# A change to a kernel

A Trainium2 kernel in raw Bass for eight cores. Each change is traced through the code before it is run; then its result is given, and at the end why.

## The inputs

From the reference program:

~~~python
D_MODEL = 1024
BATCH = 8
SEQ = 2048
DEPTH = 2
DEC_BATCH = 128
DEC_SEQ = 1
PAST_LEN = 16384
PAGE_SIZE = 128
N_MIXERS = 2
N_LAYERS_A = (DEPTH + 1) // 2
N_LAYERS_B = DEPTH // 2
D_FF = 2816
CONV_A_WIDTH = 31
CONV_B_WIDTH = 3
RMS_EPS = 1e-6
LN_EPS = 1e-5
FFN_RES_WEIGHT = 0.5
kernel_name = "hybrid_conformer_shortconv_decoder_step"
def setup_inputs(seed: int = 0) -> dict:
    key = jax.random.key(seed)
    ks = iter(jax.random.split(key, 32))
    f32 = jnp.float32
    D = D_MODEL
    def nrm(shape, scale):
        return jax.random.normal(next(ks), shape, f32) * scale
    def gain(shape):
        return 1.0 + 0.02 * jax.random.normal(next(ks), shape, f32)
    return {
        "x_prompt": nrm((BATCH, SEQ, D), 1.0),
        "x_sample": nrm((DEC_BATCH, DEC_SEQ, D), 1.0),
        "state_conv_a": nrm((N_LAYERS_A, DEC_BATCH, CONV_A_WIDTH - 1, D), 1.0),
        "state_conv_b": nrm((N_LAYERS_B, DEC_BATCH, CONV_B_WIDTH - 1, D), 1.0),
        "ffn1_norm": gain((DEPTH, D)),
        "ffn1_w_gate": nrm((DEPTH, D, D_FF), D ** -0.5),
        "ffn1_w_up": nrm((DEPTH, D, D_FF), D ** -0.5),
        "ffn1_w_down": nrm((DEPTH, D_FF, D), D_FF ** -0.5),
        "mix_norm": gain((DEPTH, D)),
        "ffn2_norm": gain((DEPTH, D)),
        "ffn2_w_gate": nrm((DEPTH, D, D_FF), D ** -0.5),
        "ffn2_w_up": nrm((DEPTH, D, D_FF), D ** -0.5),
        "ffn2_w_down": nrm((DEPTH, D_FF, D), D_FF ** -0.5),
        "final_norm": gain((D,)),
        "a_w_pw1": nrm((N_LAYERS_A, D, 2 * D), D ** -0.5),
        "a_b_pw1": nrm((N_LAYERS_A, 2 * D), 0.02),
        "a_w_dw": nrm((N_LAYERS_A, CONV_A_WIDTH, D), CONV_A_WIDTH ** -0.5),
        "a_b_dw": nrm((N_LAYERS_A, D), 0.02),
        "a_ln_g": gain((N_LAYERS_A, D)),
        "a_ln_b": nrm((N_LAYERS_A, D), 0.02),
        "a_w_pw2": nrm((N_LAYERS_A, D, D), D ** -0.5),
        "a_b_pw2": nrm((N_LAYERS_A, D), 0.02),
        "b_w_in": nrm((N_LAYERS_B, D, 3 * D), D ** -0.5),
        "b_w_conv": nrm((N_LAYERS_B, CONV_B_WIDTH, D), CONV_B_WIDTH ** -0.5),
        "b_w_out": nrm((N_LAYERS_B, D, D), D ** -0.5),
    }
~~~

## The kernel

This version passes the check below. Parts that the changes do not touch are left out, as marked.

~~~python
import collections
import contextlib
import numpy as np
import concourse.bass as bass
import concourse.mybir as mybir
from concourse.bass_utils import run_bass_kernel_spmd
F32 = mybir.dt.float32
BF16 = mybir.dt.bfloat16
U8 = mybir.dt.uint8
I16 = mybir.dt.int16
U32 = mybir.dt.uint32
AF = mybir.ActivationFunctionType
# ... lines 13 to 15 left out
D = 1024
DFF = 2816
SEQ = 2048
NSAMP = 16
TT = SEQ + NSAMP
KC = 8
CA_W = 31
CB_W = 3
TILES = [(0, 412), (412, 412), (824, 412), (1236, 412), (1648, 416)]
NT = len(TILES)
# ... lines 26 to 28 left out
FFN_GROUPS = [(0, 6), (6, 8), (14, 8)]
# ... lines 30 to 45 left out
NCONST = 416
PH = 4
PW = SEQ // PH
JTAPS = [9, 9, 8, 8]
JOFF = [0, 9, 18, 26]
NTAP = 34
VPAD = 8
VW = VPAD + PW
NG = D // 32
DG_SLOTS = 3
NSLOT = 6
SLOT_ELEMS = 2048
HB_W = 2080
O_X = 0
O_XN = O_X + KC * TT * 4
O_HB = O_XN + KC * TT * 2
O_WR = O_HB + KC * HB_W * 2
O_CONST = O_WR + NSLOT * SLOT_ELEMS * 2
O_WQP = O_CONST + NCONST * 4
O_MASK = O_WQP + NG * NTAP * 4
O_ONES = O_MASK + 64
O_ST = O_ONES + 256
O_RS = O_ST + 4096
O_SQ = O_RS + 4096
O_S = O_SQ + 8192
O_CB = O_S
O_DG = O_CB + 16384
O_SM = O_DG + DG_SLOTS * 4 * 9 * 32 * 2
O_VLAST = O_SM
# ... lines 75 to 78 left out
O_CSB = O_TS + 128
O_QS = O_CSB + 512
# ... lines 81 to 87 stand in the diff
NORMAL_ORDER = [(jj, ti) for jj in range(2) for ti in range(NT)]
FIRST_ORDER = [(0, 0), (0, 1), (1, 0), (1, 1), (0, 2), (1, 2), (0, 3), (1, 3), (0, 4), (1, 4)]
# ... lines 90 to 94 left out
NORM_GAIN = [C_FFN1N[0], C_MIXN[0], C_FFN2N[0], C_FFN1N[1], C_MIXN[1], C_FFN2N[1], C_FINN]
# ... lines 96 to 99 left out
    def __init__(self, by, name, step=1):
        self.by = by
        self.name = name
        self.step = step
        self.value = {}
        self.place = {}
    def bind(self, handle, clock):
        self.handle = handle
        self.total = 0
        self.clock = clock
    def up(self, *key):
        self.total += self.step
        self.clock[self.by] = self.clock.get(self.by, 0) + self.step
        assert self.value.setdefault(key, self.total) == self.total, (self.name, key)
        self.place[key] = self.clock[self.by]
        return self.handle, self.step
    def at(self, *key):
        return self, self.value.get(key, self.step), self.place.get(key, self.step)
class Waits:
    def __init__(self):
        self.covered = {}
    def new(self, *marks):
        out = []
        for mark in marks:
            if mark is None:
                continue
            sig, value, place = mark
            if self.covered.get(sig.by, 0) < place:
                self.covered[sig.by] = place
                out.append((sig.handle, value))
        return out
    def must(self, mark):
        sig, value, place = mark
        self.covered[sig.by] = max(self.covered.get(sig.by, 0), place)
        return sig.handle, value
def weight_units():
    def ffn(f):
        for j0, n in FFN_GROUPS:
# ... lines 138 to 150 left out
    for cp in range(4):
        for kind in "chb":
            yield "bin", kind, cp
    for mp in range(4):
        yield "bout", mp
    yield from ffn(3)
# ... lines 157 to 171 stand in the diff
        self.next_stat ^= 1
        return b
# ... lines 174 to 177 left out
    def queue_norm(self, n, ti, rest=0):
        self.later.append((n, ti, -1))
        for _ in range(rest):
# ... lines 181 to 225 left out
    def products(self, f, j, ti):
        yield from self.need(ti)
        item = f, j, ti, self.bank(), self.bank()
        yield ("products",) + item
# ... lines 230 to 238 stand in the diff
        yield "in_squares", 1
        item0 = yield from self.products(0, 0, 0)
        yield from self.warm(8)
        yield from self.norm_in(1, (0, 6))
        item1 = yield from self.products(0, 1, 0)
# ... lines 244 to 250 left out
        for i, (j, ti) in enumerate(order):
            item = yield from self.products(0, j, ti)
# ... lines 253 to 260 left out
                    yield "square", 0, tt, c
            yield from self.pump(8 if i == 15 else 4)
# ... lines 263 to 269 stand in the diff
            for m in range(KC):
                yield (kind,) + key + (m, ti, self.bank())
# ... lines 272 to 276 left out
                elif 0 < ti < NT - 1 and m == 2:
                    self.queue_norm(nxt, ti - 1, 2)
# ... lines 279 to 303 stand in the diff
    def ln_vector(self, q, c):
# ... lines 305 to 312 left out
        elif c in (5, 7):
            yield "z_mean", i0 + (4 if c == 5 else 6)
        elif c in (6, 8):
# ... lines 316 to 319 left out
        elif c in (3, 4, 6, 8):
            yield "z_silu", q * KC + {3: 0, 4: 2, 6: 4, 8: 6}[c]
    def mixer_a(self):
# ... lines 323 to 327 left out
        for cp in range(4):
            for it, (cc, ti) in enumerate(FIRST_ORDER if cp == 0 else NORMAL_ORDER):
                c = cp * 2 + cc
                yield from self.need(ti)
                yield "pw1", c, ti, self.bank(), self.bank(), self.st()
                yield from self.pump(3, hold=cp == 0 and it < 3)
                if ti == NT - 1:
                    yield "sample_conv", c
                    yield "relay_in", c
# ... lines 337 to 344 stand in the diff
        for i, (q, c) in enumerate(CONV_ITEMS):
# ... lines 346 to 395 left out
        tail_squares = {3: (0, 1), 4: (2, 3), 5: (4,), 6: (5, 6), 7: (7,)}
# ... lines 397 to 403 stand in the diff
                yield "pw2_update", ti, m, b
                todo = [(ti, m)]
                if ti == 1:
                    todo = [(0, c) for c in range(KC)] if m == 0 else [(1, c) for c in tail_squares.get(m, ())]
# ... lines 408 to 418 left out
    def in_proj(self, kind, c, ti):
# ... lines 420 to 424 left out
        for ti in range(NT):
            b = yield from self.in_proj("b", c, ti)
            yield "y", c, ti, b
    def mixer_b(self):
        yield ("b_start",)
        for cp in range(KC // 2):
# ... lines 431 to 433 left out
            for c, ti in order:
                bc = yield from self.in_proj("c", c, ti)
# ... lines 436 to 452 left out
        yield from self.tiled_final_stage("bout", BOUT_UPDATE, ())
# ... lines 454 to 459 left out
    for step in Order().whole():
# ... lines 461 to 465 left out
SLOT, FOLLOWS = ring_slots()
# ... lines 467 to 472 left out
def emit(nc, signals):
    def din(name, shape):
        return nc.dram_tensor(name, list(shape), F32, kind="ExternalInput").ap()
    def dout(name, shape):
        return nc.dram_tensor(name, list(shape), F32, kind="ExternalOutput").ap()
    xT = din("xT", [D, TT])
    consts = din("consts", [128, NCONST])
    wq = din("wq", [128, NG * NTAP])
# ... lines 481 to 493 left out
    nap = dout("nap", [D, 30])
    nas = dout("nas", [D, NSAMP * 30])
    nbp = dout("nbp", [D, 2])
    nbs = dout("nbs", [D, NSAMP * 2])
# ... lines 498 to 505 left out
    psum = es.enter_context(nc.psum_tensor("ps", [128, 8, 512], F32))
    def view(off, shape, dt):
        isz = 4 if dt in (F32, U32) else 2
        n = int(np.prod(shape))
        v = arena[:, off:off + n * isz].bitcast(dt)
        if len(shape) == 2:
            return v.rearrange("p (a b) -> p a b", a=shape[0])
        if len(shape) == 3:
            return v.rearrange("p (a b c) -> p a b c", a=shape[0], b=shape[1])
        return v
    X = view(O_X, [KC, TT], F32)
    XN = view(O_XN, [KC, TT], BF16)
    HB = view(O_HB, [KC, HB_W], BF16)
    WR = view(O_WR, [NSLOT, SLOT_ELEMS], BF16)
    CONST = view(O_CONST, [NCONST], F32)
    ONES = view(O_ONES, [128], BF16)
    ST = view(O_ST, [2, 512], F32)
# ... lines 523 to 528 stand in the diff
    ACCB3 = view(O_RS + 3072, [512], BF16)
    ACCB = view(O_ACCB, [512], BF16)
    CB = view(O_CB, [KC, 512], F32)
    WQP = view(O_WQP, [NG, NTAP], U32)
    WQP16 = view(O_WQP, [NG * NTAP, 2], BF16)
    WQF = view(O_DG, [NG * NTAP], F32)
    MASK32 = view(O_MASK, [16], U32)
    MASK16 = view(O_MASK, [32], I16)
    DGW = view(O_DG, [DG_SLOTS * 4, 9, 32], BF16)
# ... lines 538 to 540 left out
    VLAST = view(O_VLAST, [KC, 8, PH], F32)
# ... lines 542 to 553 left out
    UBL = view(O_SB + 1024, [KC, 2], F32)
    SBO = view(O_SB + 1088, [KC, NSAMP * 2], F32)
# ... lines 556 to 561 left out
    CBB = XN[:, 0:4, 1536:2048]
    CQ = XN[:, 4:8, 1536:2048]
    MV = view(O_SQ + 4096, [2, 512], F32)
# ... lines 565 to 570 stand in the diff
    def signal(by, name, step=1):
        sig = signals.setdefault(name, Signal(by, name, step))
        sig.bind(es.enter_context(nc.semaphore(name)), clock)
        return sig
    def landing(name):
        return signal(name, name, 16)
    consts_in = landing("consts_in")
    taps_in = landing("taps_in")
    x_in = {(ti, j): landing("x_in%d_%d" % (ti, j)) for ti in range(NT) for j in range(X_PIECES[ti])}
    half_in = [landing("half_in%d" % v) for v in range(2)]
    unit_in = [landing("unit_in%d" % s) for s in range(NSLOT)]
    sa_in = [landing("sa_in%d" % s) for s in range(2)]
    sb_in = landing("sb_in")
    relay_out = [landing("relay_out%d" % c) for c in range(KC)]
    relay_in = [landing("relay_in%d" % c) for c in range(KC)]
    nas_out = landing("nas_out")
    stored = landing("stored")
# ... lines 588 to 593 stand in the diff
    convolved = signal("pe", "convolved")
    ln_summed = signal("pe", "ln_summed")
    sample_summed = signal("pe", "sample_summed")
# ... lines 597 to 608 stand in the diff
    mean_squared = signal("act", "mean_squared")
    ln_silued = signal("act", "ln_silued")
    c_copied = signal("act", "c_copied")
    last_u = signal("act", "last_u")
    tap2_done = signal("act", "tap2_done")
# ... lines 614 to 619 stand in the diff
    taps_cast = signal("dve", "taps_cast")
    taps_built = signal("dve", "taps_built")
# ... lines 622 to 629 left out
    sample_short = signal("dve", "sample_short")
    y_made = signal("dve", "y_made")
# ... lines 632 to 637 stand in the diff
    def slot_view(u):
        rows = dict(FFN_GROUPS)[u[2]] if len(u) == 4 else KC
        return WR[:, SLOT[u], 0:rows * 256].rearrange("p (a b) -> p a b", a=rows)
# ... lines 641 to 662 left out
        for upd, after in NORM_AFTER_UPDATE.items():
# ... lines 664 to 667 left out
        t0, w = TILES[ti]
# ... lines 669 to 704 left out
    def prompt_part(ti):
        return TILES[ti][1] if ti < NT - 1 else LASTP
    def tensor(e):
# ... lines 708 to 719 stand in the diff
                mm.then_inc(*done)
        def xn_terms(unit, half, n, ti, first):
            t0, w = TILES[ti]
            wv = slot_view(unit)
            return [(wv[:, k, half * 128:half * 128 + 128], XN[:, k, t0:t0 + w],
                     (first if k == 0 else []) + [applied.at(n, ti, k)]) for k in range(KC)]
        def unit_mark(unit, half=1):
            if unit in UNITS[0:2] and half == 0:
                return half_in[UNITS.index(unit)].at(0)
            return unit_in[SLOT[unit]].at(unit)
        for x in new(ones_set.at(0)):
            e.wait_ge(*x)
        for what, *a in Order().whole():
# ... lines 733 to 748 left out
            elif what == "warm":
# ... lines 750 to 753 left out
                for j in range(n):
                    mm = e.matmul(psum[:, b, 0:w], ONES, ONES[:, 0:1].broadcast_to([128, w]), start=True, stop=True)
                mm.then_inc(*warmed.up(warmed.total))
                freed[b] = warmed.at(warmed.total - 1)
            elif what == "products":
                f, j, ti, bg, bu = a
                w = TILES[ti][1]
                ug, uu = (f, "gate", j - j % 2), (f, "up", j - j % 2)
                group(bg, w, xn_terms(ug, j % 2, FFN_NORM[f], ti, [unit_mark(ug, j % 2), freed.get(bg)]), None)
# ... lines 763 to 775 stand in the diff
            elif what == "norm_sum":
                n, ti, bank = a
                w = TILES[ti][1]
# ... lines 779 to 793 left out
            elif what == "pw1":
                c, ti, ba, bg, s = a
                w = TILES[ti][1]
                ua, ug = ("pw1", "a", c // 2), ("pw1", "g", c // 2)
# ... lines 798 to 841 left out
            elif what == "pw2":
# ... lines 843 to 845 left out
                wv = slot_view(unit)
                first = [freed.get(b)] + [ln_silued.at("samples") if q == PH else ln_silued.at(q * KC + KC - 1) for q in PW2_NEEDS[ti]]
# ... lines 848 to 851 left out
            elif what == "in_proj":
                kind, c, ti, b = a
# ... lines 854 to 861 left out
            elif what == "bout":
# ... lines 863 to 865 left out
                wv = slot_view(unit)
                first = [freed.get(b), y_made.at(KC - 1, ti, "tile" if ti < NT - 1 else "samples"), unit_mark(unit)]
# ... lines 868 to 870 left out
    def scalar(e):
        waits = Waits()
        new, must = waits.new, waits.must
        st_freed = [None, None]
        roots_free = None
        squares_read = None
        after_a = None
# ... lines 878 to 883 stand in the diff
                (ti,) = a
                t0, w = TILES[ti]
# ... lines 886 to 888 left out
                for j in range(X_PIECES[ti]):
                    e.activation(out=SQ[:, j * n:(j + 1) * n, 0:w], in_=X[:, j * n:(j + 1) * n, t0:t0 + w], func=AF.Square)._wait_ge(
                        *must(x_in[ti, j].at(0))).then_inc(*in_squared.up(ti, j))
                squares_read = in_summed.at(ti)
            elif what == "square":
# ... lines 894 to 913 left out
                if m == (KC - 3 if split_norm(n, ti) else KC - 1):
                    tile_added = added.at(n, ti, m)
# ... lines 916 to 947 left out
            elif what == "norm_apply":
                n, ti, c, bank = a
                t0, w = TILES[ti]
                if split_norm(n, ti) and c == 5:
                    for x in new(applied.at(n, ti, c)):
                        e.wait_ge(*x)
                    e.dma_start(out=ydst[:, c - 1:c + 1, t0:t0 + w], in_=X[:, c - 1:c + 1, t0:t0 + w]).then_inc(*stored.up("y", ti, c))
                if split_norm(n, ti) and c == KC - 1:
# ... lines 956 to 958 left out
                    e.dma_start(out=ydst[:, c - 1:c + 1, t0:t0 + w], in_=X[:, c - 1:c + 1, t0:t0 + w]).then_inc(*stored.up("y", ti, c))
            elif what == "gate":
                f, j, ti, bg, bu, s = a
                w = TILES[ti][1]
                for x in new(st_freed[s]):
                    e.wait_ge(*x)
# ... lines 965 to 970 stand in the diff
                for x in new(st_freed[s]):
                    e.wait_ge(*x)
                e.activation(out=ST[:, s, 0:w], in_=psum[:, bg, 0:w], func=AF.Sigmoid, bias=ccol(C_BPW1 + 8 + c), scale=1.0)._wait_ge(
                    *must(pw1ed.at(c, ti))).then_inc(*sigmoided.up(c, ti))
                st_freed[s] = v_made.at(c, ti, "tile" if ti == 0 else "samples" if ti == NT - 1 else "last")
            elif what == "sample_conv":
                (c,) = a
                sl = c % 2
                e.activation(out=SO[:, :, 0:29], in_=SA[:, sl, :, 1:30], func=AF.Copy)._wait_ge(
                    *must(sample_conved.at(c, 1))).then_inc(*state_shifted.up(c, 0))
                e.activation(out=SO[:, :, 29], in_=VS[:, c, :], func=AF.Copy)._wait_ge(
# ... lines 982 to 991 left out
            elif what in ("ln_mean_square", "sample_mean_square"):
                key, w, s1b = (a[0], PW, ln_banks(a[0])[0]) if what == "ln_mean_square" else ("samples", NSAMP, a[0][0])
# ... lines 994 to 998 left out
            elif what in ("ln_root", "sample_root"):
                key, w, s2b = (a[0], PW, ln_banks(a[0])[1]) if what == "ln_root" else ("samples", NSAMP, a[0][1])
# ... lines 1001 to 1051 left out
    def vector(e):
        waits = Waits()
        new, must = waits.new, waits.must
# ... lines 1055 to 1057 left out
        for what, *a in Order().whole():
            if what == "in_squares":
                squares_read = in_summed.at(a[0])
            elif what == "norm_apply":
# ... lines 1062 to 1068 left out
                if split_norm(n, ti):
                    both = psum[:, bank[0]:bank[1] + 1:bank[1] - bank[0], 0:w // 2]
                    of_x = X[:, c, t0:t0 + w].rearrange("p (h t) -> p h t", h=2)
                    for h0, h1 in ((0, 1), (1, 2)) if c == 2 else ((0, 2),):
                        done = e.scalar_tensor_tensor(out=of_x[:, h0:h1, :], in0=of_x[:, h0:h1, :], scalar=ccol(NORM_GAIN[n] + c),
                                                      in1=both[:, h0:h1, :], op0=ALU.mult, op1=ALU.mult)._wait_ge(
                            *must(rooted.at("rms", n, ti, h1 - 1)))
                    done.then_inc(*applied.up(n, ti, c))
                    continue
                e.scalar_tensor_tensor(out=dst[:, c, t0:t0 + w], in0=X[:, c, t0:t0 + w], scalar=ccol(NORM_GAIN[n] + c),
                                       in1=root_of(n, ti, bank), op0=ALU.mult, op1=ALU.mult)._wait_ge(
                    *must(rooted.at("rms", n, ti))).then_inc(*applied.up(n, ti, c))
            elif what == "gate":
                f, j, ti, bg, bu, s = a
                t0, w = TILES[ti]
# ... lines 1084 to 1089 stand in the diff
                upd = FFN_FIRST_UPDATE[f] + gi
                for x in new(x_before(upd, m, ti)):
                    e.wait_ge(*x)
                if split_norm(NORM_AFTER_UPDATE.get(upd), ti) and m == KC - 1:
                    for h, cols in enumerate(halves(ti)):
                        xh = X[:, m, t0 + cols.start:t0 + cols.stop]
                        e.scalar_tensor_tensor(out=xh, in0=psum[:, b, cols], scalar=0.5, in1=xh, op0=ALU.mult, op1=ALU.add)._wait_ge(
                            *must(downed.at(f, gi, m, ti))).then_inc(*last_updated.up(h))
                    continue
                e.scalar_tensor_tensor(out=X[:, m, t0:t0 + w], in0=psum[:, b, 0:w], scalar=0.5, in1=X[:, m, t0:t0 + w],
                                       op0=ALU.mult, op1=ALU.add)._wait_ge(
                    *must(downed.at(f, gi, m, ti))).then_inc(*updated.up(upd, m, ti))
# ... lines 1102 to 1219 left out
            elif what == "y":
# ... lines 1221 to 1225 left out
                e.tensor_tensor(out=HB[:, c, t0:t0 + wp], in0=t_of(c)[:, t0:t0 + wp], in1=psum[:, b, 0:wp], op=ALU.mult)._wait_ge(
                    *must(projected.at("b", c, ti))).then_inc(*y_made.up(c, ti, "tile"))
                if ti == NT - 1:
                    for x in new(sample_short.at(c, 1)):
                        e.wait_ge(*x)
                    e.tensor_tensor(out=HB[:, c, t0 + wp:t0 + w], in0=TSS[:, c, :], in1=psum[:, b, wp:w],
                                    op=ALU.mult).then_inc(*y_made.up(c, ti, "samples"))
            elif what == "bout":
                m, ti, b = a
                t0, w = TILES[ti]
                for x in new(x_before(BOUT_UPDATE, m, ti)):
                    e.wait_ge(*x)
                e.tensor_tensor(out=X[:, m, t0:t0 + w], in0=psum[:, b, 0:w], in1=X[:, m, t0:t0 + w], op=ALU.add)._wait_ge(
# ... lines 1239 to 1249 stand in the diff
            e.wait_ge(*x)
        for half in range(2):
            if half:
                load_x(e, 1)
            for v in range(2):
                c0 = half * 128
                e.dma_start(out=slot_view(UNITS[v])[:, :, c0:c0 + 128], in_=unit_source(UNITS[v])[:, :, c0:c0 + 128]).then_inc(
                    *(unit_in[v].up(UNITS[v]) if half else half_in[v].up(0)))
        for ti in range(2, NT):
# ... lines 1259 to 1261 left out
        for what, *a in Order().whole():
            if what == "square":
# ... lines 1264 to 1273 left out
                last = m == (KC - 3 if split_norm(n, ti) else KC - 1)
                acc = ring[:, 0, :]
                mine = ring[:, 1 + i % nr, :]
                other = ring[:, 1 + (i - 1) % nr, :] if m == 1 else acc
# ... lines 1278 to 1283 left out
                if last:
                    tile_added = added.at(n, ti, m)
            elif what == "norm_apply":
                n, ti, c, bank = a
                if on_pool(n, ti, c):
# ... lines 1289 to 1291 left out
                    e.tensor_tensor(out=X[:, c, t0:t0 + w], in0=X[:, c, t0:t0 + w], in1=pool_root(ti),
                                    op=ALU.mult).then_inc(*pool_applied.up(n, ti, c))
# ... lines 1294 to 1296 left out
            elif what == "refill":
                unit, last = a
                if unit in FOLLOWS:
# ... lines 1300 to 1305 stand in the diff
                for x in new(evicted.at(i), ln_read[r]):
                    e.wait_ge(*x)
                if i % 2 == 1:
                    e.tensor_tensor(out=CBB[:, r, :], in0=cslot(i - 1), in1=cslot(i), op=ALU.add)
                e.tensor_tensor(out=CQ[:, r, :], in0=cslot(i), in1=cslot(i), op=ALU.mult).then_inc(*ln_squared.up(i))
                ln_read[r] = ln_summed.at(i)
            elif what == "sample_squares":
# ... lines 1313 to 1315 left out
                e.tensor_tensor(out=CQ_S, in0=CSB, in1=CSB, op=ALU.mult).then_inc(*sample_squared.up(0))
    def sync(e):
        waits = Waits()
# ... lines 1319 to 1329 stand in the diff
                c, ti, ba, bg, s = a
                if ti == NT - 1:
# ... lines 1332 to 1334 left out
            elif what == "sample_conv":
# ... lines 1336 to 1338 left out
                e.dma_start(out=nas[c * 128:(c + 1) * 128, :], in_=SO.rearrange("p s k -> p (s k)")).then_inc(*nas_out.up(c))
# ... lines 1340 to 1351 left out
            elif what == "nap":
                for x in new(v_made.at(KC - 1, NT - 1, "last")):
                    e.wait_ge(*x)
                e.dma_start(out=nap.rearrange("(c p) k -> p c k", p=128),
                            in_=VLAST.rearrange("p c t q -> p c (t q)")[:, :, 2:32]).then_inc(*stored.up("nap"))
            elif what == "b_start":
                for x in new(downed.at(2, 2, KC - 1, NT - 1)):
                    e.wait_ge(*x)
                e.dma_start(out=SBI, in_=sB.rearrange("(c p) s -> p c s", p=128)).then_inc(*sb_in.up(0))
            elif what == "b_states_out":
                for x in new(last_u.at(KC - 1, 0)):
                    e.wait_ge(*x)
                e.dma_start(out=nbp.rearrange("(c p) k -> p c k", p=128), in_=UBL).then_inc(*stored.up("nbp"))
                for x in new(last_u.at(KC - 1, 1)):
                    e.wait_ge(*x)
                e.dma_start(out=nbs.rearrange("(c p) s -> p c s", p=128), in_=SBO).then_inc(*stored.up("nbs"))
            elif what == "norm_apply":
                n, ti, c, bank = a
                t0, w = TILES[ti]
                if split_norm(n, ti) and c >= KC - 2:
                    for x in new(applied.at(n, ti, c)):
                        e.wait_ge(*x)
                    e.dma_start(out=ydst[:, c, t0:t0 + w], in_=X[:, c, t0:t0 + w]).then_inc(*stored.up("y", ti, c))
                elif n == FINAL and c % 2 == 1 and not (ti == NT - 1 and c in (1, 5)):
                    for x in new((pool_applied if on_pool(n, ti, c) else applied).at(n, ti, c)):
                        e.wait_ge(*x)
                    e.dma_start(out=ydst[:, c - 1:c + 1, t0:t0 + w], in_=X[:, c - 1:c + 1, t0:t0 + w]).then_inc(*stored.up("y", ti, c))
        e.wait_ge(stored.handle, max(stored.value.values()))
        e.wait_ge(nas_out.handle, max(nas_out.value.values()))
    with nc.Block() as block:
        block.tensor(tensor)
        block.scalar(scalar)
        block.vector(vector)
# ... lines 1385 to 1477 left out
~~~

## The check

Each version is built for the chip and then run in the instruction-level simulator with its race detector on. The run must end, and the outputs must be finite and agree with the reference within bounds. A version can fail by a data race, a semaphore race, a deadlock, NaN or inf, wrong values, a read of memory that it has not written, or a refusal by the build. The simulator fills memory that was never written with NaN and refuses most reads of bytes that still belong to an earlier tile. The race detector takes semaphore waits and drains, with what follows from them, as order. Queue order serves between TensorE's matmuls and transposes, except in the row-tile case below; on another engine it does not order a compute instruction's write after an earlier compute instruction's read, whatever the distance. It also counts as data races, when nothing orders them, two engines on one PSUM bank and 32-partition quadrant, reads included; two matmuls from different row tiles of one tiling mode into one bank and quadrant; and two Pool instructions in which different Q7 cores both read or both write the same 16 partitions, the cores being counted from each operand's start partition. A wait on an engine's compute instruction covers its earlier compute instructions. Most reads of SBUF or PSUM bytes last written under another tensor's name are refused, padding included.

## Change 1, to the kernel above

~~~diff
--- before.py
+++ after.py
@@ -81,7 +81,11 @@
 O_U = O_S
 O_T = O_U + 16384
 O_SB = O_T + 8192
-O_ACCB = max(O_SB + 4096, O_QS + 512)
+NPAIR = 2
+TW = TILES[0][1]
+O_TSUM = O_S
+O_WSUM = O_TSUM + NPAIR * 3 * 4 * TW * 2
+O_ACCB = max(O_SB + 4096, O_QS + 512, O_WSUM + 12 * 1024)
 ARENA = O_ACCB + 1024
 X_PIECES = [4, 2, 2, 1, 1]
 SUM_AT = 3
@@ -157,15 +161,18 @@
 UNITS = list(weight_units())
 class Order:
     def __init__(self):
-        self.next_bank = 0
-        self.nbanks = 6
+        self.use_banks(6)
         self.next_stat = 0
+        self.next_set = 0
+        self.sum_set = {}
         self.next_st = 0
         self.later = collections.deque()
         self.sum_bank = {}
+    def use_banks(self, n):
+        self.banks = collections.deque(range(n))
     def bank(self):
-        b = self.next_bank
-        self.next_bank = (b + 1) % self.nbanks
+        b = self.banks.popleft()
+        self.banks.append(b)
         return b
     def stat(self):
         b = 6 + self.next_stat
@@ -230,9 +237,9 @@
         return item
     def gate(self, item):
         yield ("gate",) + item + (self.st(),)
-    def pair_done(self, f, j, ti):
-        yield "refill", (f, "gate", j - j % 2), ("products", f, j, ti)
-        yield "refill", (f, "up", j - j % 2), ("products", f, j, ti)
+    def pair_done(self, f, j, last):
+        yield "refill", (f, "gate", j - j % 2), last
+        yield "refill", (f, "up", j - j % 2), last
     def first_group(self):
         yield "in_squares", 0
         yield from self.norm_in(0, (5, 2, 2, 6))
@@ -263,7 +270,7 @@
             if i in sums:
                 self.queue_norm(0, sums[i])
             if (j, ti) in ((1, 4), (3, 4), (5, 4)):
-                yield from self.pair_done(0, j, ti)
+                yield from self.pair_done(0, j, ("products", 0, j, ti))
     def tiled_final_stage(self, kind, upd, key):
         nxt = NORM_AFTER_UPDATE[upd]
         for ti in range(NT):
@@ -279,25 +286,94 @@
                 elif ti == NT - 1 and m == 1:
                     self.queue_norm(nxt, ti - 1, 1)
         self.queue_norm(nxt, NT - 1)
+    def weight_sums(self, f, j):
+        self.sum_set[f, j] = self.next_set
+        self.next_set ^= 1
+        yield "weight_sums", f, j, self.sum_set[f, j]
+    def seven_products(self, f, j, p):
+        ga, gb, ua, ub, gc, uc = [self.banks.popleft() for _ in range(6)]
+        self.banks.extend((gb, ub, ga, gc, ua, uc))
+        g = "gate", (ga, gb, gc)
+        u = "up", (ua, ub, uc)
+        key = f, j, p, self.sum_set[f, j]
+        yield ("seven", 1) + g + key
+        yield ("first_copy",) + g + key
+        yield ("seven", 2) + g + key
+        yield ("sum11",) + g + key
+        yield ("seven", 1) + u + key
+        yield ("first_copy",) + u + key
+        yield ("seven", 2) + u + key
+        yield ("sum11",) + u + key
+        yield ("quarter", 0, 0, gb, ub, 0) + key
+        yield ("seven", 6) + g + key
+        yield ("second_copy",) + g + key
+        yield ("seven", 5) + g + key
+        yield ("seven", 6) + u + key
+        yield ("second_copy",) + u + key
+        yield ("seven", 7) + g + key
+        yield ("third_copy",) + g + key
+        yield ("sum22",) + g + key
+        yield ("seven", 5) + u + key
+        yield ("seven", 7) + u + key
+        yield ("third_copy",) + u + key
+        yield ("sum22",) + u + key
+        yield ("quarter", 1, 1, gb, ub, 1) + key
+        yield ("seven", 4) + g + key
+        yield ("quarter_silu", 1, 0, ga, ua, 0) + key
+        yield ("seven", 3) + g + key
+        yield ("sum12",) + g + key
+        yield ("quarter_silu", 0, 1, gc, uc, 1) + key
+        yield ("seven", 4) + u + key
+        yield ("quarter_gate", 1, 0, ga, ua, 0) + key
+        yield ("seven", 3) + u + key
+        yield ("sum12",) + u + key
+        yield ("quarter_gate", 0, 1, gc, uc, 1) + key
     def ffn(self, f, hold=3):
         rate = 4 if f == 1 else 2
         for gi, (j0, n) in enumerate(FFN_GROUPS):
             if f == 0 and gi == 0:
                 yield from self.first_group()
-            else:
-                for jp in range(0, n, 2):
-                    for it, (jj, ti) in enumerate(FIRST_ORDER if gi == 0 and jp == 0 else NORMAL_ORDER):
-                        item = yield from self.products(f, j0 + jp + jj, ti)
+            for j in range(j0, j0 + n, 2):
+                if f == 0 and gi == 0:
+                    continue
+                if j + 2 < j0 + n:
+                    yield from self.weight_sums(f, j + 2)
+                if j == 0:
+                    for it, (jj, ti) in enumerate(FIRST_ORDER):
+                        item = yield from self.products(f, jj, ti)
                         yield from self.gate(item)
                         yield from self.pump(rate if it < hold else max(rate, 3), hold=it < hold)
-                    yield from self.pair_done(f, j0 + jp + 1, NT - 1)
+                        if 4 <= it < 8:
+                            yield "column_sum", f, 0, it - 4
+                    yield from self.pair_done(f, j + 1, ("products", f, j + 1, NT - 1))
+                    continue
+                yield from self.seven_products(f, j, 0)
+                if j > 2:
+                    yield from self.seven_products(f, j, 1)
+                for jj in range(2):
+                    item = yield from self.products(f, j + jj, NT - 1)
+                    yield from self.gate(item)
+                    if j == 2:
+                        yield "column_sum", f, 1, 2 * jj
+                        yield "column_sum", f, 1, 2 * jj + 1
+                if j == 2:
+                    yield from self.seven_products(f, j, 1)
+                    yield from self.pair_done(f, j, ("seven", f, j, 1, "up", 3))
+                else:
+                    yield from self.pair_done(f, j, ("products", f, j + 1, NT - 1))
             if gi < len(FFN_GROUPS) - 1:
                 for m in range(KC):
+                    if m == 4:
+                        yield from self.weight_sums(f, j0 + n)
                     for ti in range(NT):
                         yield "down", f, gi, m, ti, self.bank()
+                    if f == 0 and gi == 0:
+                        yield "column_sum", 0, m // 4, m % 4
                     if m % 2 == 1:
                         yield "refill", (f, "down", j0, m // 2), ("down", f, gi, m, NT - 1)
             else:
+                if f == 0:
+                    yield ("taps_load",)
                 yield from self.tiled_final_stage("down", FFN_FIRST_UPDATE[f] + gi, (f, gi))
                 for mp in range(4):
                     yield "refill", (f, "down", j0, mp), ("down", f, gi, KC - 1, NT - 1)
@@ -337,8 +413,7 @@
             yield "refill", ("pw1", "a", cp), ("pw1", c, NT - 1)
             yield "refill", ("pw1", "g", cp), ("pw1", c, NT - 1)
         yield ("nap",)
-        self.nbanks = 4
-        self.next_bank = 0
+        self.use_banks(4)
         yield ("conv_start",)
         pw2_at = {20: 0, 21: 1, 22: 2, 23: 3, 25: 4, 27: 5, 29: 6, 31: 7}
         update = None
@@ -397,7 +472,7 @@
         nxt = NORM_AFTER_UPDATE[PW2_UPDATE]
         for ti in range(1, NT):
             if ti == 3:
-                self.nbanks = 6
+                self.banks.extend((4, 5))
             for m in range(KC):
                 b = self.bank()
                 yield "pw2", ti, m, b
@@ -523,6 +598,7 @@
     RS = view(O_RS, [2, 512], F32)
     SQ = view(O_SQ, [KC, 512], BF16)
     SQF = view(O_SQ, [4, 512], F32)
+    TSUM = view(O_TSUM, [NPAIR * 3 * 4, TW], BF16)
     SQA = view(O_HB + 4 * HB_W * 2, [7, 512], F32)
     SQ0 = view(O_CB, [8, 512], F32)
     ACCB0 = view(O_HB + 4 * HB_W * 2 + 14336, [512], BF16)
@@ -565,6 +641,15 @@
     ID32 = CONST[:, C_ID32:C_ID32 + 32]
     WDW = CONST[:, C_WDW:C_WDW + KC * CA_W].rearrange("p (c k) -> p c k", c=KC)
     WCB = CONST[:, C_WCB:C_WCB + KC * CB_W].rearrange("p (c k) -> p c k", c=KC)
+    def weight_sum(s, kind, i):
+        n = s * 8 + (0 if kind == "gate" else 4) + i
+        return view(O_WQP + n * 1024 if n < 4 else O_WSUM + (n - 4) * 1024, [4, 128], BF16)
+    def column_sum(p, i):
+        if i == 1:
+            t0, w = TILES[2 * p + 1]
+            return XN[:, 0:4, t0:t0 + w]
+        n = (p * 3 + {2: 0, 3: 1, 4: 2}[i]) * 4
+        return TSUM[:, n:n + 4, :]
     def ccol(c0, n=1):
         return CONST[:, c0:c0 + n]
     clock = {}
@@ -588,6 +673,7 @@
     in_summed = signal("pe", "in_summed")
     warmed = signal("pe", "warmed")
     produced = signal("pe", "produced")
+    sevened = signal("pe", "sevened")
     downed = signal("pe", "downed")
     norm_summed = signal("pe", "norm_summed")
     pw1ed = signal("pe", "pw1ed")
@@ -597,12 +683,13 @@
     pw2ed = signal("pe", "pw2ed")
     projected = signal("pe", "projected")
     bouted = signal("pe", "bouted")
-    behind = {"products": produced, "down": downed, "pw1": pw1ed, "pw2": pw2ed, "in_proj": projected, "bout": bouted}
+    behind = {"products": produced, "seven": sevened, "down": downed, "pw1": pw1ed, "pw2": pw2ed, "in_proj": projected, "bout": bouted}
     in_squared = signal("act", "in_squared")
     squared = signal("act", "squared")
     logged = signal("act", "logged")
     rooted = signal("act", "rooted")
     silued = signal("act", "silued")
+    copied = signal("act", "copied")
     sigmoided = signal("act", "sigmoided")
     state_shifted = signal("act", "state_shifted")
     evicted = signal("act", "evicted")
@@ -614,6 +701,8 @@
     ones_set = signal("dve", "ones_set")
     applied = signal("dve", "applied")
     gated = signal("dve", "gated")
+    column_summed = signal("dve", "column_summed")
+    quarter_summed = signal("dve", "quarter_summed")
     last_updated = signal("dve", "last_updated")
     updated = signal("dve", "updated")
     v_zeroed = signal("dve", "v_zeroed")
@@ -632,6 +721,7 @@
     gained = signal("act", "gained")
     spread = signal("act", "spread")
     added = signal("pool", "added")
+    weight_summed = signal("pool", "weight_summed")
     pool_applied = signal("pool", "pool_applied")
     ln_squared = signal("pool", "ln_squared")
     sample_squared = signal("pool", "sample_squared")
@@ -708,12 +798,13 @@
         waits = Waits()
         new, must = waits.new, waits.must
         freed = {}
-        def group(b, w, terms, done):
+        def group(b, w, terms, done, onto=False):
             for k, (lhs, rhs, marks) in enumerate(terms):
                 early = new(*marks)
                 for x in early[:-1]:
                     e.wait_ge(*x)
-                mm = e.matmul(psum[:, b, 0:w], lhs, rhs, start=(k == 0), stop=(k == len(terms) - 1))
+                mm = e.matmul(psum[:, b, 0:w], lhs, rhs, start=(k == 0 and not onto), stop=(k == len(terms) - 1),
+                              skip_group_check=onto)
                 for x in early[-1:]:
                     mm._wait_ge(*x)
             if done is not None:
@@ -763,13 +854,50 @@
                 group(bu, w, xn_terms(uu, j % 2, FFN_NORM[f], ti, [unit_mark(uu, j % 2), freed.get(bu)]), produced.up(f, j, ti))
                 freed[bg] = silued.at(f, j, ti)
                 freed[bu] = gated.at(f, j, ti)
+            elif what == "seven":
+                i, kind, (ba, bb, bc), f, j, p, s = a
+                n0, n1 = (slice(TILES[ti][0], TILES[ti][0] + TW) for ti in (2 * p, 2 * p + 1))
+                wv = slot_view((f, kind, j))
+                q = f, j, p, kind
+                if i == 1:
+                    b, left, right = ba, wv[:, 0:4, 0:128], XN[:, 0:4, n0]
+                    marks = [unit_mark((f, kind, j)), freed.get(ba)]
+                elif i == 2:
+                    b, left, right = bb, wv[:, 4:8, 0:128], XN[:, 4:8, n0]
+                    marks = [freed.get(bb)]
+                elif i == 3:
+                    b, left, right = bc, weight_sum(s, kind, 3), XN[:, 4:8, n1]
+                    marks = [weight_summed.at(f, j, kind, 3), quarter_summed.at(*q, 22)]
+                elif i == 4:
+                    b, left, right = ba, wv[:, 4:8, 128:256], column_sum(p, 4)
+                    marks = [column_summed.at(f, p, 4), copied.at(*q, 3)]
+                elif i == 5:
+                    b, left, right = bc, weight_sum(s, kind, 0), column_sum(p, 1)
+                    marks = [weight_summed.at(f, j, kind, 0), column_summed.at(f, p, 1), freed.get(bc)]
+                elif i == 6:
+                    b, left, right = ba, weight_sum(s, kind, 1), column_sum(p, 2)
+                    marks = [weight_summed.at(f, j, kind, 1), column_summed.at(f, p, 2), copied.at(*q, 1)]
+                else:
+                    b, left, right = ba, weight_sum(s, kind, 2), column_sum(p, 3)
+                    marks = [weight_summed.at(f, j, kind, 2), column_summed.at(f, p, 3), copied.at(*q, 2)]
+                group(b, TW, [(left[:, k, :], right[:, k, :], marks if k == 0 else []) for k in range(4)],
+                      sevened.up(*q, i), onto=i in (3, 4, 6, 7))
+                if i == 3:
+                    if kind == "gate":
+                        freed[ba] = silued.at(f, j + 1, 2 * p)
+                        freed[bb] = silued.at(f, j + 1, 2 * p + 1)
+                        freed[bc] = silued.at(f, j, 2 * p + 1)
+                    else:
+                        freed[ba] = gated.at(f, j + 1, 2 * p)
+                        freed[bb] = gated.at(f, j + 1, 2 * p + 1)
+                        freed[bc] = gated.at(f, j, 2 * p + 1)
             elif what == "down":
                 f, gi, m, ti, b = a
                 t0, w = TILES[ti]
                 j0, n = FFN_GROUPS[gi]
                 ud = (f, "down", j0, m // 2)
                 wv = slot_view(ud)
-                first = [freed.get(b), gated.at(f, j0 + n - 1, ti), unit_mark(ud)]
+                first = [freed.get(b), gated.at(f, j0 + n - 2, ti), gated.at(f, j0 + n - 1, ti), unit_mark(ud)]
                 group(b, w, [(wv[:, jj, m % 2 * 128:m % 2 * 128 + 128], HB[:, jj, t0:t0 + w], first if jj == 0 else [])
                              for jj in range(n)], downed.up(f, gi, m, ti))
                 freed[b] = updated.at(FFN_FIRST_UPDATE[f] + gi, m, ti)
@@ -878,6 +1006,7 @@
         tile_added = None
         count = collections.Counter()
         ring_read = {}
+        copy_read = [None] * 4
         sample_mean_read = None
         for what, *a in Order().whole():
             if what == "in_squares":
@@ -965,6 +1094,25 @@
                 e.activation(out=ST[:, s, 0:w], in_=psum[:, bg, 0:w], func=AF.Silu)._wait_ge(
                     *must(produced.at(f, j, ti))).then_inc(*silued.up(f, j, ti))
                 st_freed[s] = gated.at(f, j, ti)
+            elif what in ("first_copy", "second_copy", "third_copy"):
+                kind, (ba, bb, bc), f, j, p, s = a
+                q = f, j, p, kind
+                row = (0 if kind == "gate" else 1) + (2 if what == "second_copy" else 0)
+                i, n = {"first_copy": (1, 1), "second_copy": (6, 2), "third_copy": (7, 3)}[what]
+                for x in new(tile_added, copy_read[row]):
+                    e.wait_ge(*x)
+                e.activation(out=SQF[:, row, 0:TW], in_=psum[:, ba, 0:TW], func=AF.Copy)._wait_ge(
+                    *must(sevened.at(*q, i))).then_inc(*copied.up(*q, n))
+                copy_read[row] = quarter_summed.at(*q, {1: 11, 2: 12, 3: 22}[n])
+            elif what in ("quarter", "quarter_silu"):
+                m, n, bg, bu, s, f, j, p, _ = a
+                ti = 2 * p + n
+                for x in new(st_freed[s]):
+                    e.wait_ge(*x)
+                ready = sevened.at(f, j, p, "gate", 4) if (m, n) == (1, 0) else quarter_summed.at(f, j, p, "gate", 10 * m + n + 11)
+                e.activation(out=ST[:, s, 0:TW], in_=psum[:, bg, 0:TW], func=AF.Silu)._wait_ge(
+                    *must(ready)).then_inc(*silued.up(f, j + m, ti))
+                st_freed[s] = gated.at(f, j + m, ti)
             elif what == "pw1":
                 c, ti, ba, bg, s = a
                 w = TILES[ti][1]
@@ -1084,6 +1232,55 @@
                 jj = j - max(j0 for j0, _ in FFN_GROUPS if j0 <= j)
                 e.tensor_tensor(out=HB[:, jj, t0:t0 + w], in0=ST[:, s, 0:w], in1=psum[:, bu, 0:w], op=ALU.mult)._wait_ge(
                     *must(silued.at(f, j, ti))).then_inc(*gated.up(f, j, ti))
+            elif what == "column_sum":
+                f, p, step = a
+                n0, n1 = (slice(TILES[ti][0], TILES[ti][0] + TW) for ti in (2 * p, 2 * p + 1))
+                last = 5 if f == 0 else 1
+                if step == 0:
+                    if f == 1:
+                        for x in new(nas_out.at(KC - 1), stored.at("nap")):
+                            e.wait_ge(*x)
+                    if f == 3:
+                        for x in new(stored.at("nbs")):
+                            e.wait_ge(*x)
+                    e.tensor_tensor(out=column_sum(p, 3), in0=XN[:, 4:8, n1], in1=XN[:, 0:4, n1],
+                                    op=ALU.subtract).then_inc(*column_summed.up(f, p, 3))
+                elif step == 1:
+                    for x in new(produced.at(f, last, 2 * p + 1)):
+                        e.wait_ge(*x)
+                    e.tensor_tensor(out=column_sum(p, 1), in0=XN[:, 0:4, n1], in1=XN[:, 0:4, n0],
+                                    op=ALU.subtract)._wait_ge(*must(column_summed.at(f, p, 3))).then_inc(*column_summed.up(f, p, 1))
+                elif step == 2:
+                    e.tensor_tensor(out=column_sum(p, 2), in0=XN[:, 4:8, n1], in1=column_sum(p, 1),
+                                    op=ALU.subtract)._wait_ge(*must(column_summed.at(f, p, 1))).then_inc(*column_summed.up(f, p, 2))
+                else:
+                    e.tensor_tensor(out=column_sum(p, 4), in0=XN[:, 4:8, n0], in1=column_sum(p, 2),
+                                    op=ALU.subtract)._wait_ge(*must(column_summed.at(f, p, 2))).then_inc(*column_summed.up(f, p, 4))
+            elif what in ("sum11", "sum22", "sum12"):
+                kind, (ba, bb, bc), f, j, p, s = a
+                q = f, j, p, kind
+                row = (0 if kind == "gate" else 1) + (2 if what == "sum12" else 0)
+                if what == "sum11":
+                    out, other, ready, mark, n = bb, bb, sevened.at(*q, 2), copied.at(*q, 1), 11
+                elif what == "sum22":
+                    out, other, ready, n = bb, bc, copied.at(*q, 3), 22
+                    mark = (silued if kind == "gate" else gated).at(f, j, 2 * p)
+                else:
+                    out, other, ready, mark, n = bc, bc, sevened.at(*q, 3), copied.at(*q, 2), 12
+                for x in new(mark):
+                    e.wait_ge(*x)
+                e.tensor_tensor(out=psum[:, out, 0:TW], in0=SQF[:, row, 0:TW], in1=psum[:, other, 0:TW],
+                                op=ALU.add)._wait_ge(*must(ready)).then_inc(*quarter_summed.up(*q, n))
+            elif what in ("quarter", "quarter_gate"):
+                m, n, bg, bu, s, f, j, p, _ = a
+                ti = 2 * p + n
+                t0 = TILES[ti][0]
+                jj = j + m - max(j0 for j0, _ in FFN_GROUPS if j0 <= j)
+                up = sevened.at(f, j, p, "up", 4) if (m, n) == (1, 0) else quarter_summed.at(f, j, p, "up", 10 * m + n + 11)
+                for x in new(up):
+                    e.wait_ge(*x)
+                e.tensor_tensor(out=HB[:, jj, t0:t0 + TW], in0=ST[:, s, 0:TW], in1=psum[:, bu, 0:TW], op=ALU.mult)._wait_ge(
+                    *must(silued.at(f, j + m, ti))).then_inc(*gated.up(f, j + m, ti))
             elif what == "down":
                 f, gi, m, ti, b = a
                 t0, w = TILES[ti]
@@ -1239,11 +1436,12 @@
                     *must(bouted.at(m, ti))).then_inc(*updated.up(BOUT_UPDATE, m, ti))
     def gpsimd(e):
         waits = Waits()
-        new = waits.new
+        new, must = waits.new, waits.must
         tile_added = None
         acc_read = {}
         count = collections.Counter()
         ln_read = [None] * 4
+        set_read = [None] * 2
         def load_unit(u):
             e.dma_start(out=slot_view(u), in_=unit_source(u)).then_inc(*unit_in[SLOT[u]].up(u))
         for x in new(x_in[0, 0].at(0)):
@@ -1300,6 +1498,33 @@
                     for x in new(behind[last[0]].at(*last[1:])):
                         e.wait_ge(*x)
                     load_unit(FOLLOWS[unit])
+            elif what == "weight_sums":
+                f, j, s = a
+                if f == 1 and j == 2:
+                    for x in new(nas_out.at(KC - 1), stored.at("nap")):
+                        e.wait_ge(*x)
+                if f == 3 and j == 2:
+                    for x in new(stored.at("nbs")):
+                        e.wait_ge(*x)
+                for x in new(set_read[s]):
+                    e.wait_ge(*x)
+                for first in range(2):
+                    for kind in ("gate", "up"):
+                        wv = slot_view((f, kind, j))
+                        for x in new(unit_in[SLOT[f, kind, j]].at((f, kind, j))):
+                            e.wait_ge(*x)
+                        s0, s1, s2, s3 = (weight_sum(s, kind, i) for i in range(4))
+                        a11, a21 = wv[:, 0:4, 0:128], wv[:, 0:4, 128:256]
+                        a12, a22 = wv[:, 4:8, 0:128], wv[:, 4:8, 128:256]
+                        if first == 0:
+                            e.tensor_tensor(out=s0, in0=a21, in1=a22, op=ALU.add).then_inc(*weight_summed.up(f, j, kind, 0))
+                            e.tensor_tensor(out=s2, in0=a11, in1=a21, op=ALU.subtract).then_inc(*weight_summed.up(f, j, kind, 2))
+                        else:
+                            e.tensor_tensor(out=s1, in0=s0, in1=a11, op=ALU.subtract)._wait_ge(
+                                *must(weight_summed.at(f, j, kind, 0))).then_inc(*weight_summed.up(f, j, kind, 1))
+                            e.tensor_tensor(out=s3, in0=a12, in1=s1, op=ALU.subtract)._wait_ge(
+                                *must(weight_summed.at(f, j, kind, 1))).then_inc(*weight_summed.up(f, j, kind, 3))
+                set_read[s] = sevened.at(f, j, 1, "up", 3)
             elif what == "ln_square":
                 (i,) = a
                 r = i % 4
@@ -1319,11 +1544,12 @@
         new = waits.new
         load_x(e, 0)
         e.dma_start(out=CONST, in_=consts).then_inc(*consts_in.up(0))
-        for x in new(x_in[NT - 1, 0].at(0)):
-            e.wait_ge(*x)
-        e.dma_start(out=WQF, in_=wq).then_inc(*taps_in.up(0))
         for what, *a in Order().whole():
-            if what == "state_in":
+            if what == "taps_load":
+                for x in new(produced.at(0, DFF // 128 - 1, NT - 1)):
+                    e.wait_ge(*x)
+                e.dma_start(out=WQF, in_=wq).then_inc(*taps_in.up(0))
+            elif what == "state_in":
                 (c,) = a
                 e.dma_start(out=SA[:, c].rearrange("p s k -> p (s k)"), in_=sA[c * 128:(c + 1) * 128, :]).then_inc(*sa_in[c].up(c))
             elif what == "pw1":
~~~

### Trace

1. Hunks in order.
 - Constants: `O_TSUM = O_S`, 2·3·4·412·2 = 19776 B. `O_WSUM` is 19776 past `O_S`, 12 KiB long. ACCB moves to at least O_S+32064.
 - `Order`: the bank counter becomes a deque, and weight-sum sets alternate 0/1.
 - `pair_done` takes a mark. `seven_products` uses six banks. `ffn` is rewritten, and `taps_load` is added.
 - Banks 4 and 5 are appended at `ti == 3`.
 - Views `TSUM`, `weight_sum` (four of sixteen over WQP) and `column_sum` (number 1 in place in XN).
 - Signals `sevened`, `copied`, `column_summed`, `quarter_summed`, `weight_summed`.
 - New PE, ACT, DVE and Pool branches; the two last gain waits on `nas_out` and `stored`.
 - Sync loads `wq` at `taps_load`, after `produced`.

2. Algebra. S1=A21+A22, S2=S1−A11, S3=A11−A21, S4=A12−S2; T1=B12−B11, T2=B22−T1, T3=B22−B12, and number 4 is B21−T2. ba holds M1, then M1+M6, then +M7, then +M4, which is C21. bb holds M1+M2 = C11, later U3+M5 = C22. bc holds M5+M3, and with copy 2 it is C12. The quarter arguments (0,0), (1,1), (1,0), (0,1) name those banks, so the values agree.

3. Does `start=False` add? Products 6, 7 and 4 go onto ba, whose columns M1 wrote with `start=True`; product 3 goes onto bc after M5. The Trainium skill's PSUM page says the bits stay set until another first matmul in that bank, and none comes between. DVE and ACT do not change the bits.

4. PSUM order. Product 6 waits for `copied.at(*q, 1)`, 7 for copy 2, 4 for copy 3, and 3 for `quarter_summed.at(*q, 22)`. `sum22` overwrites bb only after `silued` or `gated` of (f, j, 2p). It reads M5 in bc after `copied 3`, which follows product 7, issued after product 5. `freed` is set to the last reader of each bank. One DVE input is PSUM, one SBUF, and the output is fp32: legal.

5. SQF rows. First and third copies share row 0/1, second copies use row 2/3. `copy_read[row]` names sums 11, 22 and 12, and `tile_added` keeps out Pool's ring reads. Later squares wait for `updated` from DVE, behind every sum. No loose write here.

6. XN in place. Step 1 overwrites tile 2p+1 after `produced.at(f, last, 2*p+1)`: last is 5 for f=0, 1 otherwise. For f=1, (1,1) is item 3 and the steps follow items 4 to 7. For p=1 at j=2, products take only tile 4. RAW within DVE is closed by `must(column_summed...)`; the first step's XN was covered by an earlier `silued` wait, which lies behind PE's `applied` wait.

7. HB and down. DVE gates (1,0) last for even tiles and (0,1) last for odd ones; `down` waits for both `j0+n-2` and `j0+n-1`. The next norm's XN write follows updates that waited for `downed`, behind every seven on PE.

8. Weight sets and refills. At the start of j the sums for j+2 take the set last read by j−2, whose wait is `sevened.at(f, j, 1, "up", 3)`, the last PE product of that pair that reads the set. For j=2 the refill mark is the same seven; for the others it is tile 4's product, which comes later. No cycle follows from the list order.

9. Taps. WQF spans O_S+16384 to +20736, over TSUM and WSUM. Its load waits for `produced.at(0, 21, 4)`, issued after every seven of f=0. Where DVE casts the taps is in left-out lines; nothing is concluded from that.

10. New waits on `stored`. At f=1, DVE step 0 and Pool's `weight_sums` both do `new(nas_out.at(KC - 1), stored.at("nap"))`. What number is `stored.at("nap")`? `up` does `self.total += self.step` and records `self.value[key] = total`, so the number depends on the order in which the engine functions are traced. `signals` is kept by name and `at` falls back to `step`, so values for later functions come from an earlier tracing pass.

11. The block registers `block.tensor(tensor)`, `block.scalar(scalar)`, `block.vector(vector)` first; sync's definition is last. Scalar itself calls `stored.up("y", ti, c)`: for a split norm at c == 5, and again at line 959 for what sync leaves out (`not (ti == NT - 1 and c in (1, 5))`). These are traced before sync's `stored.up("nap")`. With two such calls, their values are 16 and 32, so "nap" records 48, not 16; even one call makes it 32.

12. Was this numbering harmless before? The only earlier printed wait on `stored` is sync's final `max(stored.value.values())`, the total, which does not care about order. `nas_out` is raised by sync alone, so its value is right. The fault is therefore confined to the new keyed waits.

13. Run to f=1. Sync has issued only the `nap` store, so the semaphore reaches 16. Scalar's stores of y wait for the final norm (`n == FINAL` or a split norm), which needs f=1's products. Pool at `weight_sums 1 2` waits for 48 and never makes `weight_summed.at(1, 2, ...)`; DVE stops at its first column sum, after item 4. PE then waits for gates and sums, ACT for `gated`, and sync's next stores for `last_u`. Nothing raises `stored` to 48. The `nbs` wait at f=3 has the same inflation: 48 real against about 80 recorded.

14. Does `new` drop the wait as already covered? `covered["stored"]` starts at 0 on DVE and Pool and `place` is positive, so the wait is emitted.

15. Weighing. The arithmetic, banks and buffer reuse hold on the printed lines up to f=1. The keyed wait on a semaphore counted across two issuing engines is unreachable on every schedule, given that scalar is traced before sync. The forecast is a hang at the start of the second feed-forward block.

Verdict before the run: it deadlocks (chance of passing: 7 in 100).

### Result

The version deadlocked.

~~~text
DeadlockException: Deadlock detected!
simulate(): machine quiescent with 40 timeline(s) still parked — deadlock:
  core 0 I-14718: parked on SemWait { wait: SyncWait { sync_type: semaphore, id: 170, ant_name: Some("gated"), wait_mode: sem_ge_imm, wait_value: Some(116), wait_reg: None }, receive_overhead_ns: 4 }
  core 0 I-16998: parked on SemWait { wait: SyncWait { sync_type: semaphore, id: 140, ant_name: Some("stored"), wait_mode: sem_ge_imm, wait_value: Some(48), wait_reg: None }, receive_overhead_ns: 11 }
  core 0 I-19434: parked on SemWait { wait: SyncWait { sync_type: semaphore, id: 140, ant_name: Some("stored"), wait_mode: sem_ge_imm, wait_value: Some(48), wait_reg: None }, receive_overhead_ns: 8 }
  core 0 I-20458: parked on SemWait { wait: SyncWait { sync_type: semaphore, id: 145, ant_name: Some("downed"), wait_mode: sem_ge_imm, wait_value: Some(360), wait_reg: None }, receive_overhead_ns: 0 }
  core 0 I-5168: parked on SemWait { wait: SyncWait { sync_type: semaphore, id: 169, ant_name: Some("applied"), wait_mode: sem_ge_imm, wait_value: Some(119), wait_reg: None }, receive_overhead_ns: 29 }
[cut]
~~~

## Trying a fix

Steps 10 to 13 found this fault: two timelines of core 0 are parked on `stored` at 48, the number recorded for "nap" behind scalar's two y stores. The printed message is cut. The repair must count the state stores apart from y, "nbs" and the earlier "nbp" included.

~~~diff
--- before.py
+++ after.py
@@ -671,4 +671,5 @@
     nas_out = landing("nas_out")
     stored = landing("stored")
+    state_stored = landing("state_stored")
     in_summed = signal("pe", "in_summed")
     warmed = signal("pe", "warmed")
@@ -1239,8 +1240,8 @@
                 if step == 0:
                     if f == 1:
-                        for x in new(nas_out.at(KC - 1), stored.at("nap")):
+                        for x in new(nas_out.at(KC - 1), state_stored.at("nap")):
                             e.wait_ge(*x)
                     if f == 3:
-                        for x in new(stored.at("nbs")):
+                        for x in new(state_stored.at("nbs")):
                             e.wait_ge(*x)
                     e.tensor_tensor(out=column_sum(p, 3), in0=XN[:, 4:8, n1], in1=XN[:, 0:4, n1],
@@ -1502,8 +1503,8 @@
                 f, j, s = a
                 if f == 1 and j == 2:
-                    for x in new(nas_out.at(KC - 1), stored.at("nap")):
+                    for x in new(nas_out.at(KC - 1), state_stored.at("nap")):
                         e.wait_ge(*x)
                 if f == 3 and j == 2:
-                    for x in new(stored.at("nbs")):
+                    for x in new(state_stored.at("nbs")):
                         e.wait_ge(*x)
                 for x in new(set_read[s]):
@@ -1580,5 +1581,5 @@
                     e.wait_ge(*x)
                 e.dma_start(out=nap.rearrange("(c p) k -> p c k", p=128),
-                            in_=VLAST.rearrange("p c t q -> p c (t q)")[:, :, 2:32]).then_inc(*stored.up("nap"))
+                            in_=VLAST.rearrange("p c t q -> p c (t q)")[:, :, 2:32]).then_inc(*state_stored.up("nap"))
             elif what == "b_start":
                 for x in new(downed.at(2, 2, KC - 1, NT - 1)):
@@ -1588,8 +1589,8 @@
                 for x in new(last_u.at(KC - 1, 0)):
                     e.wait_ge(*x)
-                e.dma_start(out=nbp.rearrange("(c p) k -> p c k", p=128), in_=UBL).then_inc(*stored.up("nbp"))
+                e.dma_start(out=nbp.rearrange("(c p) k -> p c k", p=128), in_=UBL).then_inc(*state_stored.up("nbp"))
                 for x in new(last_u.at(KC - 1, 1)):
                     e.wait_ge(*x)
-                e.dma_start(out=nbs.rearrange("(c p) s -> p c s", p=128), in_=SBO).then_inc(*stored.up("nbs"))
+                e.dma_start(out=nbs.rearrange("(c p) s -> p c s", p=128), in_=SBO).then_inc(*state_stored.up("nbs"))
             elif what == "norm_apply":
                 n, ti, c, bank = a
@@ -1604,4 +1605,5 @@
                     e.dma_start(out=ydst[:, c - 1:c + 1, t0:t0 + w], in_=X[:, c - 1:c + 1, t0:t0 + w]).then_inc(*stored.up("y", ti, c))
         e.wait_ge(stored.handle, max(stored.value.values()))
+        e.wait_ge(state_stored.handle, max(state_stored.value.values()))
         e.wait_ge(nas_out.handle, max(nas_out.value.values()))
     with nc.Block() as block:
~~~

On `state_stored` only sync counts: "nap" is 16, "nbp" 32, "nbs" 48. The wait for 48 therefore also covers the read of UBL, over which the weight sums lie. The later increments of "nbp" and "nbs" come behind the second block's products, so behind the wait for 16. One more semaphore is needed. The larger risk is a race or wrong value that the hang hid in blocks 1 to 3, with buffers partly placed in left-out lines. Chance of passing: 72 in 100.

The patched version passed the check.

The run confirms that, with the state stores counted apart, the hang is gone and nothing it hid fails the check; the patched version was not run on a chip. The patch cures the fault and gives up no part of the change; the f=3 wait also covers the `nbp` read of UBL. That scalar makes exactly "two y stores" rests partly on left-out conditions. Moving `nbp` was not tested alone, so its need is not proven.

## Why change 1 failed

The deciding rule comes from the code: `Signal.up` records a count when an engine function is traced, while the semaphore rises as the DMAs finish. A keyed value marks its own increment if the raises happen in tracing order; here the raises counted before it come after the wait. Before the change, the only printed wait on `stored` was the final one for the total, which no order of tracing alters. A chip would hang too, since its semaphore also stops at 16; not run.

The trace in hindsight. The forecast was right for the right cause, and steps 10 to 13 decided it. Two details of step 13 are off. It says "sync's next stores for `last_u`", but `b_start` comes first and waits for `downed.at(2, 2, KC - 1, NT - 1)`, which is 3·3·8·5 = 360, the printed wait. Step 13's "PE then waits for gates and sums" is most likely false: the engines are not printed, but with two lines for DVE and Pool on `stored`, sync on `downed` and ACT on `gated`, the fifth line, `applied` 119, is left for PE, which waits for a norm output that the stopped DVE does not make. Step 11's two scalar calls rested partly on left-out conditions, and step 10's earlier tracing pass on unprinted lines; the printed 48 supports both. Step 13's `nbs` fault is gone in the patched version, where "nbs" is recorded as 48 and reached at 48.

To carry over. When a change first waits for one keyed increment of a semaphore that several engines' functions raise, compare the count recorded in tracing order with the increments that can land at run time before that wait has to end.
